# A change to a kernel

A Trainium2 kernel in Tile for eight cores. Each change is traced through the code before it is run; then its result is given, and at the end why.

## The inputs

From the reference program:

~~~python
D_MODEL = 1024
BATCH = 1
SEQ = 512
DEPTH = 1
GRID_W = 64
CTX_LEN = 256
D_CONV = 1024
CONV_WIDTH = 31
N_HEADS = 8
QK_NOPE = 128
QK_ROPE = 64
V_DIM = 128
Q_LORA = 384
KV_LORA = 256
ROPE_THETA = 10000.0
Q_BLOCK = 128
ATTN_SCALE = (QK_NOPE + QK_ROPE) ** -0.5
D_FF = ((8 * D_MODEL // 3 + 255) // 256) * 256
EPS = 1e-6
_OFF_Q = 2 * D_CONV
_OFF_KV = _OFF_Q + Q_LORA
_OFF_KR = _OFF_KV + KV_LORA
_OFF_GATE = _OFF_KR + QK_ROPE
D_IN = _OFF_GATE + 2 * D_MODEL
kernel_name = "hybrid_conformer_mla_dit_block"
_first_inputs = setup_float32
_narrow_inputs = setup_float32
~~~

The reference program's inputs, by name, type and shape, before any split over the cores:

~~~text
x: bfloat16 [1, 512, 1024]
c: bfloat16 [1, 1024]
ctx: bfloat16 [1, 256, 1024]
c_ctx: bfloat16 [1024]
w_mod: bfloat16 [1, 1024, 6144]
b_mod: bfloat16 [1, 6144]
g_mix: bfloat16 [1, 1024]
g_ffn: bfloat16 [1, 1024]
w_in: bfloat16 [1, 1024, 4800]
g_q: bfloat16 [1, 384]
g_kv: bfloat16 [1, 256]
w_uq: bfloat16 [1, 384, 1536]
w_ukv: bfloat16 [1, 256, 2048]
w_o_mla: bfloat16 [1, 1024, 1024]
w_dw: bfloat16 [1, 31, 1024]
b_dw: bfloat16 [1, 1024]
ln_g: bfloat16 [1, 1024]
ln_b: bfloat16 [1, 1024]
w_pw: bfloat16 [1, 1024, 1024]
w_out: bfloat16 [1, 1024, 1024]
w_13: bfloat16 [1, 1024, 5632]
w_2: bfloat16 [1, 2816, 1024]
g_final: bfloat16 [1024]
~~~

## The kernel

This version passes the check below.

~~~python
import numpy as np
import concourse.bass as bass
import concourse.tile as tile
from concourse import mybir
BF = mybir.dt.bfloat16
H = mybir.dt.float16
F32 = mybir.dt.float32
AF = mybir.ActivationFunctionType
OP = mybir.AluOpType
AX = mybir.AxisListType
G = [list(range(8))]
P = 128
EPS = 1e-6
SCALE = 192.0 ** -0.5
ALL = ("core_a", "core_b", "hbm")
def input_shard_spec():
    return {
        "x": (None, ("core_a", "core_b"), None), "ctx": (None, ("core_a", "core_b"), None),
        "b_dw": (None, ALL),
        "w_dw": (None, None, ALL), "w_uq": (None, None, ALL), "w_ukv": (None, None, ALL),
    }
def _tables():
    tok = np.arange(512)
    inv = 10000.0 ** (-np.arange(0, 32, 2, dtype=np.float64) / 32.0)
    ang = np.zeros((64, 512))
    sgn = np.zeros((64, 1))
    for i in range(64):
        pos = tok // 64 if i < 32 else tok % 64
        ang[i] = pos * inv[i % 16]
        sgn[i] = -1.0 if (i % 32) < 16 else 1.0
    cs = np.concatenate([np.cos(ang), np.sin(ang) * sgn], axis=0)
    perm = np.zeros((128, 128))
    for i in range(64):
        perm[i, i] = 1.0
        perm[i ^ 16, 64 + i] = 1.0
    dup = np.zeros((128, 128))
    for i in range(64):
        for a in (0, 64):
            for b in (0, 64):
                dup[a + i, b + i] = 1.0
    big = np.concatenate([np.eye(128), perm, dup, cs], axis=1).astype(np.float16)
    flags = np.zeros((8, 128, 4), np.float32)
    for r in range(8):
        m = 1.0 - r % 2
        flags[r, :, 0] = m
        flags[r, :, 1] = 1.0 - m
        flags[r, :, 2] = 1.0 / 384 if r % 2 == 0 else 1.0 / 256
    return big, flags.reshape(1024, 4)
def kernel(tc: tile.TileContext, ins: dict, outs: list) -> None:
    nc = tc.nc
    v, act, pe, gp, sp = nc.vector, nc.scalar, nc.tensor, nc.gpsimd, nc.sync
    from contextlib import ExitStack
    es = ExitStack()
    es.enter_context(nc.allow_non_contiguous_dma("strided weight slices"))
    es.enter_context(nc.allow_low_precision("16-bit activations"))
    big_np, flag_np = _tables()
    cdram = nc.inline_tensor(big_np, name="ctab")
    fdram = nc.inline_tensor(flag_np, name="ftab")
    pool = es.enter_context(tc.sbuf_pool(name="sb", bufs=1))
    share = {"wm01": "B", "h2E0": "B", "wag": "C", "h2E2": "C", "hxE": "A", "yE": "A",
             "wl": "E", "x1E": "E", "yn": "f0", "x2": "f0", "ye": "f1", "h2": "f1",
             "latEx": "L", "wm24": "L", "w2": "w2", "hE0": "kp", "hE1": "krr", "hE2": "kn", "hh0": "vv", "hh1": "xn", "hh2": "cn", "m1": "sg",
             "ot": "w_out", "accP": "m2", "accPb": "uc2", "tmp0": "f0", "tmp1": "f1", "tmp2": "xn", "tmp3": "cn", "riE": "ct", "h2E1": "xt", "yE": "w_pw", "x1b": "diag"}
    def T(shape, dt, name):
        return pool.tile(shape, dt, name=name, tag=share.get(name, name))
    def xchg(dst, src, stream, pat="R p f -> S p R f", a2a=False):
        with tc.collective(replica_groups=G, shared_outs=[dst], sems=1, stream=stream) as cc:
            (recv,) = cc.sems
            kw = {"rearrange" if a2a else "repeat": pat}
            inc = cc.remote_dma_broadcast_einops(dst, src, remote_sem=recv, **kw)
            cc.wait_inc(recv, inc, acquire=[dst])
    class Group:
        def __init__(self, outs, stream):
            self.cm = tc.collective(replica_groups=G, shared_outs=outs, sems=len(outs), stream=stream)
            self.cc = self.cm.__enter__()
            self.sems = list(self.cc.sems)
        def send(self, dst, src, pat="R p f -> S p R f", a2a=False):
            kw = {"rearrange" if a2a else "repeat": pat}
            sem = self.sems.pop(0)
            inc = self.cc.remote_dma_broadcast_einops(dst, src, remote_sem=sem, **kw)
            self.cc.wait_inc(sem, inc, acquire=[dst])
        def close(self):
            self.cm.__exit__(None, None, None)
    A2A = "R p S f -> S p R f"
    row = lambda ap: ap.flatten().rearrange("(a b) -> a b", b=P)
    ms = tc.manual_schedule(engines={mybir.EngineType.PE, mybir.EngineType.Activation, mybir.EngineType.DVE, mybir.EngineType.SP, mybir.EngineType.Pool})
    es.enter_context(ms)
    I32 = mybir.dt.int32
    epst = T([P, 1], F32, "epst")
    c2 = T([P, 2, 8], BF, "c2")
    xt = T([P, 1024], BF, "xt")
    ct = T([64, 1024], BF, "ct")
    ctab = T([P, 896], H, "ctab")
    vecA = T([61, P], BF, "vecA")
    vecC = T([64, P], BF, "vecC")
    fl = T([P, 4], F32, "fl")
    ident, perm, dup, csq = ctab[:, 0:P], ctab[0:64, P:2 * P], ctab[:, 2 * P:3 * P], ctab[:, 384:896]
    sp.dma_start(out=xt[:], in_=ins["x"][0])
    act.dma_start(out=c2[:, 0, :], in_=ins["c"][0].rearrange("(p k) -> p k", p=P))
    act.dma_start(out=c2[:, 1, :], in_=ins["c_ctx"][:].rearrange("(p k) -> p k", p=P))
    act.dma_start(out=ct[:], in_=ins["ctx"][0])
    act.preload_act_table_set("natural_log_exp_and_others")
    pid = sp.partition_id()
    c_id = pid % 2
    wmv = ins["w_mod"][0].rearrange("(p k) c -> p k c", p=P)
    winv = ins["w_in"][0].rearrange("(k p) c -> p k c", p=P)
    wm01 = T([P, 8, 256], BF, "wm01")
    sp.dma_start(out=wm01[:], in_=wmv[:, :, bass.ds(pid * 256, 256)])
    sp.dma_start(out=vecA[0:48, :], in_=row(ins["b_mod"][:, :]))
    sp.dma_start(out=vecA[48:56, :], in_=row(ins["g_mix"][:, :]))
    sp.dma_start(out=vecA[56:59, :], in_=row(ins["g_q"][:, :]))
    sp.dma_start(out=vecA[59:61, :], in_=row(ins["g_kv"][:, :]))
    sp.dma_start(out=fl[:], in_=fdram[bass.ds(pid * P, P), :])
    wl = T([P, 8, 384], BF, "wl")
    for k in (0, 2):
        sp.dma_start(out=wl[:, k:k + 2], in_=winv[:, k:k + 2, bass.ds(2048 + c_id * 384, 384)])
    v.memset(epst[:], EPS)
    ones = T([P, P], BF, "ones")
    v.memset(ones[:], 1.0)
    ss = T([P, 2], F32, "ss")
    rs = T([P, 2], F32, "rs")
    v.memset(ss[:], 1.0)
    gt = T([P, 3], F32, "gt")
    v.memset(gt[:], 1.0)
    up = T([P, 542], BF, "up")
    gp.memset(up[:], 0.0)
    kp = T([P, 768], H, "kp")
    gp.memset(kp[64:128, 512:768], 0.0)
    pidv = v.partition_id()
    tv = pidv // 2
    cv = pidv % 2
    def rsqrt(dst, src, scale):
        act.activation(dst, src, AF.Ln, scale=scale, bias=epst[:])
        act.activation(dst, dst, AF.Exp, scale=-0.5)
    wz = T([P, 512], BF, "wz")
    v.memset(wz[:], 0.0)
    def warm(n, tag):
        w = pp.tile([P, 512], F32, name="wrm", tag=tag, bufs=1)
        for _ in range(n):
            pe.matmul(w[:], wz[:, 0:P], wz[:], start=True, stop=True)
    psA = tc.psum_pool(name="psA", bufs=1)
    pp = psA.__enter__()
    small = lambda shape, dt, name: pp.tile(shape, dt, name=name, tag="small", bufs=1)
    xn = T([P, 1024], H, "xn")
    cn = T([64, 1024], H, "cn")
    ce = T([P, 16], F32, "ce")
    c2f = c2[:].rearrange("p j k -> p (j k)")
    v.tensor_scalar(ce[:], c2f, -80.0, None, OP.max)
    act.activation(ce[:], ce[:], AF.Exp, scale=-1.0)
    act.dma_start(out=ctab[:], in_=cdram[:, :])
    v.scalar_tensor_tensor(xn[:], xt[:], 1.0, xt[:], OP.mult, OP.mult, accum_out=ss[:, 0:1])
    act.activation(rs[:, 0:1], ss[:, 0:1], AF.Ln, scale=1.0 / 1024, bias=epst[:])
    act.activation(rs[:, 0:1], rs[:, 0:1], AF.Exp, scale=-0.5)
    v.tensor_scalar(ce[:], ce[:], 1.0, None, OP.add)
    v.reciprocal(ce[:], ce[:])
    sc = T([P, 8, 2], BF, "sc")
    v.tensor_tensor(sc[:].rearrange("p k j -> p j k"), ce[:].rearrange("p (j k) -> p j k", j=2), c2[:], OP.mult)
    act.activation(cn[:], ct[:], AF.Square, accum_out=ss[0:64, 1:2])
    act.activation(rs[:, 1:2], ss[:, 1:2], AF.Ln, scale=1.0 / 1024, bias=epst[:])
    act.activation(rs[:, 1:2], rs[:, 1:2], AF.Exp, scale=-0.5)
    v.tensor_scalar(xn[:], xt[:], rs[:, 0:1], None, OP.mult)
    v.tensor_copy(wl[0:1, 4, 0:1], xn[0:1, 0:1])
    sp.dma_start(out=wl[:, 4:8], in_=winv[:, 4:8, bass.ds(2048 + c_id * 384, 384)])
    wag = T([P, 2, 8, P], BF, "wag")
    for i in (1, 0):
        sp.dma_start(out=wag[:, i], in_=winv[:, :, bass.ds(i * 1024 + pid * P, P)])
    warm(4, "lp0")
    mp = small([P, 4], F32, "mp")
    for h in range(2):
        for k in range(8):
            pe.matmul(mp[:, 2 * h:2 * h + 2], wm01[:, k, h * P:(h + 1) * P], sc[:, k, :], start=(k == 0), stop=(k == 7))
    md = T([P, 4], F32, "md")
    v.tensor_copy(md[:], mp[:])
    mdE = T([P, 8, 4], F32, "mdE")
    xchg(mdE[:], md[:], "m")
    v.tensor_scalar(cn[:], ct[:], rs[0:64, 1:2], None, OP.mult)
    sp.dma_start(out=vecC[0:31, :], in_=ins["w_dw"][0])
    sp.dma_start(out=vecC[31:32, :], in_=ins["b_dw"][:, :])
    for i, n in enumerate(["g_ffn", "ln_g", "ln_b"]):
        act.dma_start(out=vecC[32 + 8 * i:40 + 8 * i, :], in_=row(ins[n][:, :]))
    act.dma_start(out=vecC[56:64, :], in_=row(ins["g_final"][:]))
    idb = T([P, P], BF, "idb")
    v.tensor_copy(idb[:], ident)
    xTp = [pp.tile([P, 4, P], H, name=f"xTp{i}") for i in range(2)]
    cTp = [pp.tile([P, 5 - 2 * i, 64], H, name=f"cTp{i}") for i in range(2)]
    for k in range(8):
        pe.transpose(xTp[k // 4][:, k % 4, :], xn[:, k * P:(k + 1) * P], ident)
    vpA = small([P, 61], BF, "vpA")
    pe.transpose(vpA[:], vecA[:], idb[0:61, 0:61])
    vA = T([P, 61], F32, "vA")
    v.tensor_copy(vA[:], vpA[:])
    warm(2, "lp1")
    for k in range(8):
        pe.transpose(cTp[k // 5][:, k % 5, :], cn[:, k * P:(k + 1) * P], ctab[0:64, 0:64])
    warm(2, "lp2")
    b1 = T([P, 8], F32, "b1")
    v.tensor_scalar(b1[:], vA[:, 8:16], 1.0, None, OP.add)
    mdv = mdE[:].rearrange("p r (h j) -> p (r h) j", h=2)
    bc2 = lambda ap: ap.unsqueeze(2).broadcast_to([P, 8, 2])
    tA = T([P, 8, 2], F32, "tA")
    tB = T([P, 8, 2], F32, "tB")
    v.tensor_tensor(tA[:], mdv[:, 8:16, :], bc2(b1[:]), OP.add)
    v.tensor_tensor(tB[:], mdv[:, 0:8, :], bc2(vA[:, 0:8]), OP.add)
    v.tensor_tensor(tA[:], tA[:], bc2(vA[:, 48:56]), OP.mult)
    wuq = T([P, 3, 192], BF, "wuq")
    wukv = T([P, 2, 256], BF, "wukv")
    hx = T([P, 8, 192], H, "hx")
    hxo = T([P, 512], H, "hxo")
    hxE = T([P, 8, 512], H, "hxE")
    wg = T([P, 8, 256], BF, "wg")
    mod_v = lambda out, src, k, j: v.tensor_scalar(out, src, tA[:, k, j:j + 1], tB[:, k, j:j + 1], OP.mult, OP.add)
    mod_a = lambda out, src, k, j: act.activation(out, src, AF.Identity, scale=tA[:, k, j:j + 1], bias=tB[:, k, j:j + 1])
    gr = Group([hxE[:, :, 0:256], hxE[:, :, 256:512]], "h")
    def own_half(i):
        v.tensor_copy(hxo[:, 256 * i:256 * i + 256].rearrange("p (k f) -> p k f", k=4), hx[:, 4 * i:4 * i + 4, bass.ds(cv * 64, 64)])
        gr.send(hxE[:, :, 256 * i:256 * i + 256], hxo[:, 256 * i:256 * i + 256])
    for k in range(4):
        mod_v(hx[:, k, 0:128], xTp[0][:, k, :], k, 0)
        mod_a(hx[:, 4 + k, 0:128], xTp[1][:, k, :], 4 + k, 0)
    own_half(0)
    for k in range(5):
        mod_v(hx[:, k, 128:192], cTp[0][:, k, :], k, 1)
        if k < 3:
            mod_a(hx[:, 5 + k, 128:192], cTp[1][:, k, :], 5 + k, 1)
        if k == 1:
            own_half(1)
    gr.close()
    for w in (wuq[0:1, 0, 0:1], wukv[0:1, 0, 0:1], wg[0:1, 0, 0:1]):
        v.tensor_copy(w, hxo[0:1, 511:512])
    sp.dma_start(out=wukv[:], in_=ins["w_ukv"][0].rearrange("(k p) c -> p k c", p=P))
    sp.dma_start(out=wuq[:], in_=ins["w_uq"][0].rearrange("(k p) c -> p k c", p=P))
    sp.dma_start(out=wg[:, 0:4], in_=winv[:, 0:4, bass.ds(2752 + pid * 256, 256)])
    gs = T([P, 3], F32, "gs")
    v.tensor_copy(gt[:, 0:2], vA[:, 59:61])
    v.tensor_scalar(gt[:], gt[:], fl[:, 1:2], None, OP.mult)
    v.scalar_tensor_tensor(gs[:], vA[:, 56:59], fl[:, 0:1], gt[:], OP.mult, OP.add)
    hxv = hxE[:].rearrange("p r (k f) -> p k r f", k=8)
    lps = [pp.tile([P, 192], F32, name=f"lp{j}", tag=f"lp{j}") for j in range(3)]
    for k in (0, 1, 5, 2, 6, 3, 4, 7):
        for j in range(3):
            pe.matmul(lps[j][:], wl[:, k, j * P:(j + 1) * P], hx[:, k, :], start=(k == 0), stop=(k == 7))
    xrp = pp.tile([P, 8, P], BF, name="xrp", tag="cTp1")
    for k in range(8):
        pe.transpose(xrp[:, k, :], xt[:, k * P:(k + 1) * P], idb[:])
    lsq = T([P, 3, 192], BF, "lsq")
    act.activation(lsq[:, 0, :], lps[0][:], AF.Square)
    act.activation(lsq[:, 1, :], lps[1][:], AF.Square)
    act.activation(lsq[:, 2, :], lps[2][:], AF.Square, scale=fl[:, 0:1])
    lsp = small([P, 192], F32, "lsp")
    for j in range(3):
        pe.matmul(lsp[:], ones[:], lsq[:, j, :], start=(j == 0), stop=(j == 2))
    lr = T([P, 192], F32, "lr")
    lrh = T([P, 192], H, "lrh")
    lr2 = T([P, 192], H, "lr2")
    act.activation(lr[:], lsp[:], AF.Ln, scale=fl[:, 2:3], bias=epst[:])
    act.activation(lrh[:], lr[:], AF.Exp, scale=-0.5)
    lg = T([P, 3, 192], H, "lg")
    for j in range(3):
        v.tensor_scalar(lg[:, j, :], lps[j][:], gs[:, j:j + 1], None, OP.mult)
    latx = T([P, 3, 128], H, "latx")
    latc = T([P, 3, 64], H, "latc")
    latEx = T([P, 8, 384], H, "latEx")
    latEc = T([P, 8, 192], H, "latEc")
    v.tensor_scalar(lr2[:], lrh[:], fl[:, 0:1], fl[:, 1:2], OP.mult, OP.add)
    gr = Group([latEx[:], latEc[:]], "l")
    for dst, e, c0, c1 in ((latx, latEx, 0, 128), (latc, latEc, 128, 192)):
        v.tensor_tensor(dst[:, 0:2, :], lg[:, 0:2, c0:c1], lrh[:, c0:c1].unsqueeze(1).broadcast_to([P, 2, c1 - c0]), OP.mult)
        v.tensor_tensor(dst[:, 2, :], lg[:, 2, c0:c1], lr2[:, c0:c1], OP.mult)
        gr.send(e[:], dst[:].rearrange("p j f -> p (j f)"))
    gr.close()
    us = T([P, 8, 128], BF, "us")
    attE = T([P, 8, 64], BF, "attE")
    gE = T([P, 8, 128], H, "gE")
    md2E = T([P, 32], F32, "md2E")
    gr = Group([us[:, :, 0:64], md2E[:].rearrange("p (r f) -> p r f", r=8), attE[:], gE[:]], "c")
    lvx = latEx[:].rearrange("p (t g) (j f) -> p g j t f", g=2, j=3)
    lvc = latEc[:].rearrange("p (t g) (j f) -> p g j t f", g=2, j=3)
    act.preload_act_table_set("exp_and_others")
    wsq = {n: T([P, 8, 1024], BF, n) for n in ("w_o_mla", "w_pw", "w_out")}
    wm24 = T([P, 8, 512], BF, "wm24")
    w13 = T([P, 8, 2, 352], BF, "w13")
    w2 = T([P, 8, 3, 512], BF, "w2")
    pieces = {"wg": (wg[0:1, 4, 0:1], wg[:, 4:8], winv[:, 4:8, bass.ds(2752 + pid * 256, 256)]),
              "m24a": (wm24[0:1, 0, 0:1], wm24[:, 0:4], wmv[:, 0:4, bass.ds(2048 + pid * 512, 512)]),
              "m24b": (wm24[0:1, 4, 0:1], wm24[:, 4:8], wmv[:, 4:8, bass.ds(2048 + pid * 512, 512)])}
    for a_, n in (("o", "w_o_mla"), ("p", "w_pw"), ("t", "w_out")):
        wv = ins[n][0].rearrange("(k p) c -> p k c", p=P)
        for i in range(4):
            pieces[f"{a_}{i}"] = (wsq[n][0:1, 2 * i, 0:1], wsq[n][:, 2 * i:2 * i + 2, :], wv[:, 2 * i:2 * i + 2, :])
    w13v = ins["w_13"][0].rearrange("(k p) (h c) -> p k h c", p=P, h=2)
    for i in range(2):
        for h in range(2):
            pieces[f"f{2 * i + h}"] = (w13[0:1, 4 * i, h, 0:1], w13[:, 4 * i:4 * i + 4, h, :],
                                      w13v[:, 4 * i:4 * i + 4, h, bass.ds(pid * 352, 352)])
    w2v = ins["w_2"][0].rearrange("(r f) c -> f r c", f=352)
    for m in range(3):
        n = P if m < 2 else 96
        for i in range(2):
            pieces[f"d{2 * m + i}"] = (w2[0:1, 4 * i, m, 0:1], w2[0:n, 4 * i:4 * i + 4, m, :],
                                      w2v[m * P:m * P + n, 4 * i:4 * i + 4, bass.ds(c_id * 512, 512)])
    def load(src, names):
        for n in names.split():
            g, dst, sr = pieces.pop(n)
            v.tensor_copy(g, src)
            sp.dma_start(out=dst, in_=sr)
    load(latc[0:1, 0, 0:1], "wg p0")
    xres = T([P, 8, 64], BF, "xres")
    v.tensor_copy(xres[:], xrp[:, :, bass.ds(cv * 64, 64)])
    gps = pp.tile([P, 512], F32, name="gps", tag="xTp0")
    aps = pp.tile([P, 512], F32, name="aps", tag="xTp1")
    sg = T([P, 512], F32, "sg")
    sgt = T([P, 8, 2, 64], H, "sgt")
    for w, p in ((wag[:, 1], gps), (wag[:, 0], aps)):
        for k in range(8):
            pe.matmul(p[:], w[:, k, :], hxv[:, k], start=(k == 0), stop=(k == 7))
        if p is gps:
            vpC = small([P, 64], BF, "vpC")
            pe.transpose(vpC[:], vecC[:], idb[0:64, 0:64])
            act.activation(sg[:], gps[:], AF.Tanh, scale=0.5)
    vC = T([P, 64], F32, "vC")
    v.tensor_copy(vC[:], vpC[:])
    hw = T([P, 31], F32, "hw")
    v.tensor_scalar(hw[:], vC[:, 0:31], 0.5, None, OP.mult)
    lnh = T([P, 16], F32, "lnh")
    v.tensor_scalar(lnh[:], vC[:, 40:56], 0.5, None, OP.mult)
    wur = T([P, 3, 128], BF, "wur")
    v.tensor_copy(wur[:, :, 0:64], wuq[:, :, 128:192])
    for s in range(2):
        for h in range(2):
            d0, s0 = 64 + s * 32 + h * 16, 128 + s * 32 + (1 - h) * 16
            v.tensor_copy(wur[:, :, d0:d0 + 16], wuq[:, :, s0:s0 + 16])
    diag = T([P, 31, P], BF, "diag")
    TA, TD = range(19, 27), range(27, 31)
    for j in range(19):
        if j % 3 == 2:
            act.activation(diag[:, j, :], idb[:], AF.Copy, scale=hw[:, j:j + 1])
        else:
            (gp if j % 3 == 0 and j < 12 else v).tensor_scalar(diag[:, j, :], idb[:], hw[:, j:j + 1], None, OP.mult)
    v.scalar_tensor_tensor(up[:, 15:527], sg[:], 1.0, aps[:], OP.add, OP.mult)
    psA.__exit__(None, None, None)
    psB = tc.psum_pool(name="psB", bufs=1, reuse_waits="tile")
    pp = psB.__enter__()
    PS = lambda: pp.tile([P, 512], F32, name="ps", tag="ps", bufs=2)
    PSS = lambda: pp.tile([P, 1024], F32, name="S", tag="S", bufs=2)
    accP = T([P, 512], F32, "accP")
    accPb = T([P, 512], BF, "accPb")
    tmps = [T([P, 512], F32, f"tmp{i}") for i in range(4)]
    def prod(i):
        j = TA[i]
        act.activation((accP if i == 0 else tmps[i % 4])[:], up[:, j:j + 512], AF.Copy, scale=hw[:, j:j + 1])
        if i:
            gp.tensor_tensor((accPb if i == 7 else accP)[:], accP[:], tmps[i % 4][:], OP.add)
    for i in range(3):
        prod(i)
    cps = []
    def conv(j0, j1):
        for j in range(j0, j1):
            pe.matmul(cps[0][:], diag[:, j, :], up[:, j:j + 512], start=(j == 0), stop=False)
    qn = T([P, 512], H, "qn")
    qr = T([P, 512], H, "qr")
    kn = T([P, 768], H, "kn")
    krr = T([P, 768], H, "krr")
    vv = T([P, 6, P], H, "vv")
    ckv = T([P, 2, 256], H, "ckv")
    p0 = PS()
    pe.matmul(p0[:], perm, lvx[0:64, 1, 2, :, :], start=True, stop=True)
    v.tensor_tensor(kp[:, 0:512], p0[:], csq, OP.mult)
    load(kp[0:1, 0:1], "p1")
    p3 = PS()
    for j in range(3):
        pe.matmul(p3[:], wur[:, j, :], lvx[:, 0, j, :, :], start=(j == 0), stop=(j == 2))
    v.scalar_tensor_tensor(qr[:], p3[:], SCALE, csq, OP.mult, OP.mult)
    v.tensor_copy(kp[0:64, 512:768].rearrange("p (t f) -> p t f", t=4), lvc[0:64, 1, 2, :, :])
    p1 = PSS()
    for j in range(2):
        pe.matmul(p1[:, 0:512], wukv[:, j, 0:128], lvx[:, 1, j, :, :], start=(j == 0), stop=(j == 1))
    for j in range(2):
        pe.matmul(p1[:, 512:768], wukv[:, j, 0:128], lvc[:, 1, j, :, :], start=(j == 0), stop=(j == 1))
    act.activation(kn[:], p1[:, 0:768], AF.Copy)
    prod(3)
    p5 = PSS()
    pe.matmul(p5[:, 0:512], dup, kp[:, 0:512], start=True, stop=True)
    pe.matmul(p5[:, 512:768], dup, kp[:, 512:768], start=True, stop=True)
    p2 = PS()
    for j in range(3):
        pe.matmul(p2[:], wuq[:, j, 0:128], lvx[:, 0, j, :, :], start=(j == 0), stop=(j == 2))
    act.activation(qn[:], p2[:], AF.Copy, scale=SCALE)
    v.tensor_copy(krr[:, 0:512], p5[:, 0:512])
    v.tensor_copy(krr[:, 512:768], p5[:, 512:768])
    v.tensor_copy(ckv[:].rearrange("p j (t f) -> p j t f", t=4), lvc[:, 1, 0:2, :, :])
    load(qr[0:1, 0:1], "p2 p3")
    cps.append(pp.tile([P, 512], F32, name="cp", tag="cp"))
    p6 = PSS()
    for t in range(6):
        for j in range(2):
            lhs = lvx[:, 1, j, t, :] if t < 4 else ckv[:, j, (t - 4) * P:(t - 3) * P]
            pe.matmul(p6[:, t * P:(t + 1) * P], lhs, wukv[:, j, 128:256], start=(j == 0), stop=(j == 1))
    act.activation(vv[:].rearrange("p t d -> p (t d)"), p6[:, 0:768], AF.Copy)
    gps2 = {}
    def gates(h, k0, k1):
        if k0 == 0:
            gps2[h] = pp.tile([P, 512], F32, name="gp", tag="cp") if h == 2 else PSS()
        for k in range(k0, k1):
            pe.matmul(gps2[h][:, 0:512], wg[:, k, h * P:(h + 1) * P], hxv[:, k], start=(k == 0), stop=(k == 7))
    def sigm(h):
        act.activation(sgt[:, :, h, :], gps2[h][:, 0:512].rearrange("p (s f) -> p s f", s=8), AF.Tanh, scale=0.5)
    accD = T([P, 512], F32, "accD")
    def tap(eng, acc, j, first):
        if first:
            eng.tensor_scalar(acc[:], up[:, j:j + 512], hw[:, j:j + 1], None, OP.mult)
        else:
            eng.scalar_tensor_tensor(acc[:], up[:, j:j + 512], hw[:, j:j + 1], acc[:], OP.mult, OP.add)
    att = T([P, 512], BF, "att")
    nm = T([P, 4], F32, "nm")
    sm = T([P, 4], F32, "sm")
    Ss, prs, pTs = {}, {}, {}
    def scores(t):
        qs = slice(t * P, (t + 1) * P)
        S = Ss[t] = PSS()
        for n0, n1 in ((0, 512), (512, 768)):
            pe.matmul(S[:, n0:n1], qn[:, qs], kn[:, n0:n1], start=True, stop=False)
            pe.matmul(S[:, n0:n1], qr[:, qs], krr[:, n0:n1], start=False, stop=True)
    def smax(t):
        v.reduce_max(nm[:, t:t + 1], Ss[t][:, 0:768], axis=AX.X, negate=True)
        prs[t] = pool.tile([P, 768], H, name="pr", tag="pr", bufs=3)
        act.activation(prs[t][:], Ss[t][:, 0:768], AF.Exp, bias=nm[:, t:t + 1], accum_out=sm[:, t:t + 1])
    def snorm(t):
        v.reciprocal(sm[:, t:t + 1], sm[:, t:t + 1])
        v.tensor_scalar(prs[t][:], prs[t][:], sm[:, t:t + 1], None, OP.mult)
    def trans(t):
        pT = pp.tile([P, 6, P], H, name="pT", tag="pT", bufs=1)
        for j in range(6):
            pe.transpose(pT[:, j, :], prs[t][:, j * P:(j + 1) * P], ident)
        pTs[t] = pool.tile([P, 6, P], H, name="pTs", tag="pTs", bufs=2)
        act.activation(pTs[t][:], pT[:], AF.Copy)
    def values(t):
        o = PS()
        for j in range(6):
            pe.matmul(o[:, 0:P], vv[:, j, :], pTs[t][:, j, :], start=(j == 0), stop=(j == 5))
        v.tensor_copy(att[:, t * P:(t + 1) * P], o[:, 0:P])
    B64 = lambda ap, n=8: ap.unsqueeze(1).broadcast_to([P, n, 64])
    K2 = [slice(0, 4), slice(4, 8)]
    uc = T([P, 512], BF, "uc")
    mean = T([P, 64], F32, "mean")
    msq = T([P, 64], F32, "msq")
    var = T([P, 64], F32, "var")
    rstd = T([P, 64], F32, "rstd")
    yn = T([P, 8, 64], F32, "yn")
    ye = T([P, 8, 64], F32, "ye")
    yv = T([P, 8, 64], BF, "yv")
    lnk = lambda c, i: lnh[:, c + 4 * i:c + 4 * i + 4].unsqueeze(2).broadcast_to([P, 4, 64])
    def ln_step(n, i):
        b, op = ((B64(rstd[:], 4), OP.mult), (lnk(0, i), OP.mult), (lnk(8, i), OP.add))[n]
        v.tensor_tensor(yn[:, K2[i]], yn[:, K2[i]], b, op)
    prod(4)
    scores(0)
    smax(0)
    scores(1)
    prod(5)
    load(nm[0:1, 0:1], "m24a")
    smax(1)
    load(nm[0:1, 1:2], "m24b")
    prod(6)
    conv(0, 6)
    tap(v, accD, TD[0], True)
    tap(v, accD, TD[1], False)
    scores(2)
    snorm(0)
    load(sm[0:1, 0:1], "o0")
    prod(7)
    act.preload_act_table_set("natural_log_exp_and_others")
    smax(2)
    conv(6, 11)
    trans(0)
    snorm(1)
    load(sm[0:1, 1:2], "o1")
    conv(11, 15)
    scores(3)
    tap(v, accD, TD[2], False)
    smax(3)
    tap(v, accD, TD[3], False)
    conv(15, 19)
    pe.matmul(cps[0][:], idb[:], accPb[:], start=False, stop=True)
    v.scalar_tensor_tensor(uc[:], cps[0][:], vC[:, 31:32], accD[:], OP.add, OP.add)
    gr.send(us[:, :, 0:64], uc[:].rearrange("p (s f) -> p s f", s=8), A2A, True)
    load(uc[0:1, 0:1], "o2 o3")
    trans(1)
    values(0)
    snorm(2)
    gates(0, 0, 4)
    values(1)
    trans(2)
    snorm(3)
    v.tensor_tensor(us[:, :, 64:128], us[:, :, 0:64], us[:, :, 0:64], OP.mult)
    load(us[0:1, 0, 64:65], "t0 t1 t2")
    stp = PS()
    for k in range(8):
        pe.matmul(stp[:, 0:128], ones[:], us[:, k, :], start=(k == 0), stop=(k == 7))
    v.tensor_scalar(mean[:], stp[:, 0:64], 1.0 / 1024, None, OP.mult)
    v.tensor_tensor(msq[:], mean[:], mean[:], OP.mult)
    v.scalar_tensor_tensor(var[:], stp[:, 64:128], 1.0 / 1024, msq[:], OP.mult, OP.subtract)
    v.tensor_scalar(var[:], var[:], 0.0, None, OP.max)
    for i in range(2):
        gp.tensor_tensor(yn[:, K2[i]], us[:, K2[i], 0:64], B64(mean[:], 4), OP.subtract)
    rsqrt(rstd[:], var[:], 1.0)
    gates(0, 4, 8)
    values(2)
    trans(3)
    act.preload_act_table_set("exp_and_others")
    gates(1, 0, 8)
    for n in range(3):
        for i in range(2):
            ln_step(n, i)
    values(3)
    gr.send(attE[:], att[:].rearrange("p (s f) -> p s f", s=8), A2A, True)
    sigm(0)
    for i in range(2):
        act.activation(ye[:, K2[i]], yn[:, K2[i]], AF.Tanh)
    sigm(1)
    gr.send(gE[:], sgt[:].rearrange("p s h f -> p s (h f)"), A2A, True)
    for i in range(2):
        v.scalar_tensor_tensor(yv[:, K2[i]], ye[:, K2[i]], 1.0, yn[:, K2[i]], OP.add, OP.mult)
    load(sgt[0:1, 7, 1, 63:64], "t3 f0 f1")
    act.preload_act_table_set("natural_log_exp_and_others")
    mp2 = PS()
    for q in range(4):
        for k in range(8):
            pe.matmul(mp2[:, q:q + 1], wm24[:, k, q * P:(q + 1) * P], sc[:, k, 0:1], start=(k == 0), stop=(k == 7))
    md2 = T([P, 4], F32, "md2")
    v.tensor_copy(md2[:], mp2[:, 0:4])
    gr.send(md2E[:].rearrange("p (r f) -> p r f", r=8), md2[:])
    gr.close()
    def proj(w, rhs, ms, alloc=None):
        p = (alloc or PS)()
        for i, m in enumerate(ms):
            for k in range(8):
                pe.matmul(p[:, i * 64:(i + 1) * 64], w[:, k, m * P:(m + 1) * P], rhs[:, k, :], start=(k == 0), stop=(k == 7))
        return p[:, 0:len(ms) * 64].rearrange("p (m f) -> p m f", f=64)
    gv = gE[:].rearrange("p r (h f) -> p (r h) f", h=2)
    m1 = T([P, 8, 64], F32, "m1")
    m2 = T([P, 8, 64], F32, "m2")
    mg = T([P, 8, 64], BF, "mg")
    yc = proj(wsq["w_pw"], yv, range(8), PSS)
    v.scalar_tensor_tensor(m2[:], gv[:, 0:8, :], 1.0, yc, OP.add, OP.mult)
    load(m2[0:1, 0, 0:1], "f2 f3")
    for k0, k1 in ((0, 4), (4, 6), (6, 8)):
        ks = slice(k0, k1)
        ym = proj(wsq["w_o_mla"], attE, range(k0, k1), PSS if k0 == 0 else PS)
        v.scalar_tensor_tensor(m1[:, ks], gv[:, 8 + k0:8 + k1, :], 1.0, ym, OP.add, OP.mult)
        v.tensor_tensor(mg[:, ks], m2[:, ks], m1[:, ks], OP.add)
    mod = T([P, 32], F32, "mod")
    v.tensor_tensor(mod[:], md2E[:], vA[:, 16:48], OP.add)
    mx2 = T([P, 8], F32, "mx2")
    v.tensor_scalar(mx2[:], mod[:, 0:8], 0.5, None, OP.mult)
    A2 = T([P, 8], F32, "A2")
    v.scalar_tensor_tensor(A2[:], mod[:, 16:24], 1.0, vC[:, 32:40], OP.add, OP.mult)
    x1 = T([P, 8, 64], F32, "x1")
    x1q = T([P, 8, 64], BF, "x1q")
    sh = T([P, 8], BF, "sh")
    v.tensor_copy(sh[:], mod[:, 8:16])
    QS = [(0, 4), (4, 6), (6, 8)]
    hb = [T([P, (k1 - k0) * 64], BF, f"hb{i}") for i, (k0, k1) in enumerate(QS)]
    h2E = [T([P, 8, (k1 - k0) * 64], BF, f"h2E{i}") for i, (k0, k1) in enumerate(QS)]
    riE = T([P, 8, 64], F32, "riE")
    gr = Group([e[:] for e in h2E] + [riE[:]], "x0")
    for i, (k0, k1) in enumerate(QS):
        n = k1 - k0
        xo = (PSS if i < 2 else PS)()
        pe.matmul(xo[:, 0:n * 64], wz[:, 0:P], wz[:, 0:n * 64], start=True, stop=False)
        for k in range(8):
            for m in range(k0, k1):
                pe.matmul(xo[:, (m - k0) * 64:(m - k0 + 1) * 64], wsq["w_out"][:, k, m * P:(m + 1) * P], mg[:, k, :], start=False, stop=(k == 7 and m == k1 - 1))
        for k in range(k0, k1):
            c = slice((k - k0) * 64, (k - k0 + 1) * 64)
            v.scalar_tensor_tensor(x1[:, k], xo[:, c], mx2[:, k:k + 1], xres[:, k], OP.mult, OP.add)
            act.activation(hb[i][:, c], x1[:, k], AF.Copy, scale=A2[:, k:k + 1])
        gr.send(h2E[i][:], hb[i][:])
    act.activation(x1q[:], x1[:], AF.Square)
    bw = pp.tile([P, 12], F32, name="bw", tag="cp")
    bwh = T([P, 12], F32, "bwh")
    bwS = T([P, 6], F32, "bwS")
    MC = [(0, 128), (128, 256), (256, 352)]
    for i in range(2):
        if i:
            warm(4, "pT")
        for m, (m0, m1_) in enumerate(MC):
            for h in range(2):
                c = 6 * i + 2 * m + h
                for k in range(4 * i, 4 * i + 4):
                    pe.matmul(bw[0:m1_ - m0, c:c + 1], w13[:, k, h, m0:m1_], sh[:, k:k + 1], start=(k % 4 == 0), stop=(k % 4 == 3))
    for m, (m0, m1_) in enumerate(MC):
        for c in (2 * m, 6 + 2 * m):
            v.tensor_copy(bwh[0:m1_ - m0, c:c + 2], bw[0:m1_ - m0, c:c + 2])
        v.tensor_tensor(bwS[0:m1_ - m0, 2 * m:2 * m + 2], bwh[0:m1_ - m0, 2 * m:2 * m + 2], bwh[0:m1_ - m0, 6 + 2 * m:8 + 2 * m], OP.add)
    warm(2, "pT")
    rp = PS()
    for k in range(8):
        pe.matmul(rp[:, 0:64], ones[:], x1q[:, k, :], start=(k == 0), stop=(k == 7))
    ri = T([P, 64], F32, "ri")
    rsqrt(ri[:], rp[:, 0:64], 1.0 / 1024)
    gr.send(riE[:], ri[:])
    gr.close()
    load(ri[0:1, 0:1], "d0 d1 d2 d3 d4 d5")
    x1b = T([P, 4, 2, 256], BF, "x1b")
    act.preload_act_table(AF.Silu)
    for t in range(4):
        act.activation(x1b[:, t].rearrange("p c f -> p (c f)"), x1[:].rearrange("p k f -> p (k f)"), AF.Copy)
    psB.__exit__(None, None, None)
    psC = tc.psum_pool(name="psC", bufs=1, reuse_waits="tile")
    pp = psC.__enter__()
    ab = [[pp.tile([P, 512], F32, name=f"ab{m}{h}", tag=f"b{2 * m + h}") for h in range(2)] for m in range(3)]
    rvs = [h2E[i][:].rearrange("p r (k f) -> p k r f", k=k1 - k0) for i, (k0, k1) in enumerate(QS)]
    for m, (m0, m1_) in enumerate(MC):
        for i in range(3):
            for h in range(2):
                for k in range(*QS[i]):
                    pe.matmul(ab[m][h][0:m1_ - m0, :], w13[:, k, h, m0:m1_], rvs[i][:, k - QS[i][0]],
                              start=(k == 0), stop=(k == 7))
    rif = riE[:].rearrange("p r f -> p (r f)")
    hE = [T([P, 8, 128], BF, f"hE{m}") for m in range(3)]
    x1E = T([P, 8, 256], BF, "x1E")
    gr = Group([hE[0][:], x1E[:], hE[1][:], hE[2][0:96]], "x1")
    for m, (m0, m1_) in enumerate(MC):
        n = m1_ - m0
        ta = pool.tile([P, 512], F32, name="ta", tag="accD", bufs=1)
        tb = pool.tile([P, 512], F32, name="tb", tag="m2", bufs=1)
        sa = pool.tile([P, 512], BF, name="sa", tag="sa", bufs=1)
        v.tensor_tensor(ta[0:n], ab[m][0][0:n, :], rif[0:n], OP.mult)
        v.tensor_tensor(tb[0:n], ab[m][1][0:n, :], rif[0:n], OP.mult)
        act.activation(sa[0:n], ta[0:n], AF.Silu, bias=bwS[0:n, 2 * m:2 * m + 1])
        hh = T([P, 4, 2, 128], BF, f"hh{m}")
        r4 = lambda ap: ap.rearrange("p (t f) -> p t f", t=4)
        v.scalar_tensor_tensor(hh[0:n, :, 0, :], r4(tb[0:n]), bwS[0:n, 2 * m + 1:2 * m + 2], r4(sa[0:n]), OP.add, OP.mult)
        v.tensor_copy(hh[0:n, :, 1, :], hh[0:n, :, 0, :])
        gr.send(hE[m][0:n], hh[0:n].rearrange("p t c f -> p (t c) f"), A2A, True)
        if m == 0:
            gr.send(x1E[:], x1b[:].rearrange("p t c f -> p (t c) f"), A2A, True)
        if m == 2:
            act.preload_act_table_set("natural_log_exp_and_others")
    gr.close()
    x1P = T([P, 2, 4, 64], BF, "x1P")
    v.tensor_copy(x1P[:].rearrange("p c k f -> p c (k f)"), x1E[:, bass.ds(2 * tv, 2), :])
    m5s = T([P, 4], F32, "m5s")
    gf = T([P, 4], F32, "gf")
    v.tensor_copy(m5s[:], mod[:, bass.ds(24 + 4 * cv, 4)])
    v.tensor_copy(gf[:], vC[:, bass.ds(56 + 4 * cv, 4)])
    z = [pp.tile([P, P], F32, name=f"z{j}", tag=f"b{j}") for j in range(4)]
    def down(j, m0, m1_):
        for m in range(m0, m1_):
            n = MC[m][1] - MC[m][0]
            for r in range(8):
                pe.matmul(z[j][:], w2[0:n, r, m, j * P:(j + 1) * P], hE[m][0:n, r, :],
                          start=(m == 0 and r == 0), stop=(m == 2 and r == 7))
    x2 = T([P, 4, P], F32, "x2")
    x2q = T([P, 4, P], BF, "x2q")
    yf = T([P, 4, P], BF, "yf")
    s1p = pp.tile([P, 1], F32, name="s1p", tag="s1p")
    yp = [pp.tile([P, n, P], BF, name=f"yp{i}", tag=t) for i, (n, t) in enumerate(((1, "yp"), (1, "b4"), (1, "b5"), (1, "b0")))]
    ys = T([P, 512], BF, "ys")
    yE = T([P, 8, 512], BF, "yE")
    s1 = T([P, 1], F32, "s1")
    s1E = T([P, 8, 1], F32, "s1E")
    gr = Group([*[yE[:, :, j * P:(j + 1) * P] for j in range(4)], s1E[:]], "x2")
    def resid(j):
        v.scalar_tensor_tensor(x2[:, j].rearrange("p (c f) -> p c f", c=2), z[j][:].rearrange("p (c f) -> p c f", c=2),
                               m5s[:, j:j + 1], x1P[:, :, j, :], OP.mult, OP.add)
        act.activation(yf[:, j], x2[:, j], AF.Copy, scale=gf[:, j:j + 1])
    def sums(j):
        act.activation(x2q[:, j], x2[:, j], AF.Square)
        pe.matmul(s1p[:], x2q[:, j], ones[:, 0:1], start=(j == 0), stop=(j == 3))
    def send(j):
        pe.transpose(yp[j][:, 0, :], yf[:, j], idb[:])
        v.tensor_copy(ys[:, j * P:(j + 1) * P], yp[j][:, 0, :])
        gr.send(yE[:, :, j * P:(j + 1) * P], ys[:, j * P:(j + 1) * P])
    for m in range(2):
        for j in range(4):
            down(j, m, m + 1)
    for j in range(4):
        down(j, 2, 3)
        resid(j)
        if j > 1:
            send(j - 2)
    send(2)
    send(3)
    for j in range(4):
        sums(j)
    act.activation(s1[:], s1p[:], AF.Copy)
    gr.send(s1E[:], s1[:])
    gr.close()
    fr = T([P, 4], F32, "fr")
    v.reduce_sum(fr[:], s1E[:].rearrange("p (t c) o -> p t (c o)", c=2), axis=AX.X)
    rsqrt(fr[:], fr[:], 1.0 / 1024)
    ot = T([P, 4, 1024], BF, "ot")
    ov = outs[0][0].rearrange("(t p) d -> p t d", p=P)
    half = [slice(0, 512), slice(512, 1024)]
    for t, c in ((0, half[0]), (3, half[0]), (0, half[1]), (3, half[1]), (1, slice(0, 1024)), (2, slice(0, 1024))):
        src = yE[:, 2 * t:2 * t + 2, :].rearrange("p c f -> p (c f)")
        if t == 3:
            act.activation(ot[:, t, c], src[:, c], AF.Copy, scale=fr[:, t:t + 1])
        else:
            v.tensor_scalar(ot[:, t, c], src[:, c], fr[:, t:t + 1], None, OP.mult)
    for t, c in ((0, half[0]), (0, half[1]), (1, slice(0, 1024)), (2, slice(0, 1024)), (3, slice(0, 1024))):
        (act if t == 3 else sp).dma_start(out=ov[:, t, c], in_=ot[:, t, c])
    psC.__exit__(None, None, None)
    es.close()
~~~

## The check

Each version is built for the chip and then run in the instruction-level simulator with its race detector on. The run must end, and the outputs must be finite and agree with the reference within bounds. A version can fail by a data race, a semaphore race, a deadlock, NaN or inf, wrong values, a read of memory that it has not written, or a refusal by the build. The simulator fills memory that was never written with NaN and refuses most reads of bytes that still belong to an earlier tile. Tile gives a tile its slot at its first write; tiles of one tag take their slots in the order in which the code first writes them, while other ready work may be reordered; a deadlock over slots is found when the kernel is built.

## Change 1, to the kernel above

~~~diff
--- before.py
+++ after.py
@@ -60,7 +60,7 @@
     share = {"wm01": "B", "h2E0": "B", "wag": "C", "h2E2": "C", "hxE": "A", "yE": "A",
              "wl": "E", "x1E": "E", "yn": "f0", "x2": "f0", "ye": "f1", "h2": "f1",
              "latEx": "L", "wm24": "L", "w2": "w2", "hE0": "kp", "hE1": "krr", "hE2": "kn", "hh0": "vv", "hh1": "xn", "hh2": "cn", "m1": "sg",
-             "ot": "w_out", "accP": "m2", "accPb": "uc2", "tmp0": "f0", "tmp1": "f1", "tmp2": "xn", "tmp3": "cn", "riE": "ct", "h2E1": "xt", "yE": "w_pw", "x1b": "diag"}
+             "ot": "w_out", "accP": "m2", "accPb": "uc2", "tmp0": "f0", "tmp1": "f1", "tmp2": "xn", "tmp3": "cn", "riE": "ct", "h2E1": "xt", "h2s": "w_o_mla", "yE": "w_pw", "x1b": "diag"}
     def T(shape, dt, name):
         return pool.tile(shape, dt, name=name, tag=share.get(name, name))
     def xchg(dst, src, stream, pat="R p f -> S p R f", a2a=False):
@@ -608,15 +608,22 @@
     psB.__exit__(None, None, None)
     psC = tc.psum_pool(name="psC", bufs=1, reuse_waits="tile")
     pp = psC.__enter__()
-    ab = [[pp.tile([P, 512], F32, name=f"ab{m}{h}", tag=f"b{2 * m + h}") for h in range(2)] for m in range(3)]
+    ab = {m: [pp.tile([P, 512], F32, name=f"ab{m}{h}", tag=f"b{2 * m + h}") for h in range(2)] for m in (2, 0, 1)}
     rvs = [h2E[i][:].rearrange("p r (k f) -> p k r f", k=k1 - k0) for i, (k0, k1) in enumerate(QS)]
+    h2s = T([P, 8, 8, 64], BF, "h2s")
     for m, (m0, m1_) in enumerate(MC):
-        for i in range(3):
-            for h in range(2):
-                for k in range(*QS[i]):
-                    pe.matmul(ab[m][h][0:m1_ - m0, :], w13[:, k, h, m0:m1_], rvs[i][:, k - QS[i][0]],
-                              start=(k == 0), stop=(k == 7))
+        steps = [(h, k) for h in range(2) for k in range(8)] if m == 2 else [(h, k) for i in range(3) for h in range(2) for k in range(*QS[i])]
+        for h, k in steps:
+            i = (k >= 4) + (k >= 6)
+            pe.matmul(ab[m][h][0:m1_ - m0, :], w13[:, k, h, m0:m1_], h2s[:, k] if m == 2 else rvs[i][:, k - QS[i][0]],
+                      start=(k == 0), stop=(k == 7))
     rif = riE[:].rearrange("p r f -> p (r f)")
+    def scaled(eng, ks):
+        for k in ks:
+            i = (k >= 4) + (k >= 6)
+            eng.tensor_tensor(h2s[:, k], rvs[i][:, k - QS[i][0]], riE[:], OP.mult)
+    scaled(v, (0, 1))
+    scaled(gp, (4, 5, 6, 7))
     hE = [T([P, 8, 128], BF, f"hE{m}") for m in range(3)]
     x1E = T([P, 8, 256], BF, "x1E")
     gr = Group([hE[0][:], x1E[:], hE[1][:], hE[2][0:96]], "x1")
@@ -625,15 +632,19 @@
         ta = pool.tile([P, 512], F32, name="ta", tag="accD", bufs=1)
         tb = pool.tile([P, 512], F32, name="tb", tag="m2", bufs=1)
         sa = pool.tile([P, 512], BF, name="sa", tag="sa", bufs=1)
-        v.tensor_tensor(ta[0:n], ab[m][0][0:n, :], rif[0:n], OP.mult)
-        v.tensor_tensor(tb[0:n], ab[m][1][0:n, :], rif[0:n], OP.mult)
-        act.activation(sa[0:n], ta[0:n], AF.Silu, bias=bwS[0:n, 2 * m:2 * m + 1])
+        if m < 2:
+            v.tensor_tensor(ta[0:n], ab[m][0][0:n, :], rif[0:n], OP.mult)
+            v.tensor_tensor(tb[0:n], ab[m][1][0:n, :], rif[0:n], OP.mult)
+        else:
+            ta, tb = ab[m]
+        act.activation(sa[0:n], ta[0:n, :], AF.Silu, bias=bwS[0:n, 2 * m:2 * m + 1])
         hh = T([P, 4, 2, 128], BF, f"hh{m}")
         r4 = lambda ap: ap.rearrange("p (t f) -> p t f", t=4)
-        v.scalar_tensor_tensor(hh[0:n, :, 0, :], r4(tb[0:n]), bwS[0:n, 2 * m + 1:2 * m + 2], r4(sa[0:n]), OP.add, OP.mult)
+        v.scalar_tensor_tensor(hh[0:n, :, 0, :], r4(tb[0:n, :]), bwS[0:n, 2 * m + 1:2 * m + 2], r4(sa[0:n]), OP.add, OP.mult)
         v.tensor_copy(hh[0:n, :, 1, :], hh[0:n, :, 0, :])
         gr.send(hE[m][0:n], hh[0:n].rearrange("p t c f -> p (t c) f"), A2A, True)
         if m == 0:
+            scaled(v, (2, 3))
             gr.send(x1E[:], x1b[:].rearrange("p t c f -> p (t c) f"), A2A, True)
         if m == 2:
             act.preload_act_table_set("natural_log_exp_and_others")
~~~

### Trace

1. Hunks in order.
 - `share` gains `"h2s": "w_o_mla"`, so a new tile joins the tag of the `w_o_mla` weights.
 - `ab` becomes a dictionary built in the order 2, 0, 1; tags are still `b0` to `b5` in `psC`.
 - `h2s = T([P, 8, 8, 64], BF, "h2s")` is new.
 - The up-projection loop walks `steps`; for m = 2 the moving operand is `h2s[:, k]` in place of `rvs`.
 - `scaled` is new and is called as `scaled(v, (0, 1))`, `scaled(gp, (4, 5, 6, 7))`, and `scaled(v, (2, 3))` inside the m = 0 trip of the later loop.
 - The later loop skips the multiplies by `rif` for m = 2 and takes `ta, tb = ab[m]` straight from PSUM.

2. Space and the tag. `w_o_mla` is [P, 8, 1024] bf16, 8·1024·2 = 16384 bytes per partition. `h2s` is 8·8·64·2 = 8192 bytes. The slot is sized to the larger, so nothing grows. The earlier tile's last readers are the three `proj(wsq["w_o_mla"], attE, ...)` calls. They sit before `mg` is complete, well before `psC`, so the slot can be handed over after them. No name in the printed code reads `wsq["w_o_mla"]` later.

3. PSUM tags. `ab[2]` has tags `b4` and `b5`, `ab[0]` has `b0` and `b1`, `ab[1]` has `b2` and `b3`. Each is [P, 512] fp32, 2 KiB, one bank. With `s1p` and `yp` that gives 8 tags in 8 banks. `z[0..3]` reuse `b0` to `b3`, and `yp[1..3]` reuse `b4`, `b5`, `b0`. Dictionary order alters which bank each tag may be given, but not the count. The indexing `ab[m][h]` works on the dictionary for m in 0, 1, 2.

4. The matmul order for m = 0 and m = 1. `steps` unrolls to i = 0: h = 0, k = 0..3, then h = 1, k = 0..3; i = 1: k = 4, 5 for each h; i = 2: k = 6, 7 for each h. `i = (k >= 4) + (k >= 6)` gives 0 for k = 3, 1 for k = 5, 2 for k = 7, and `k - QS[i][0]` gives 3, 1, 1. This is the old order and the old operands. Each h has its own bank, with start at k = 0 and stop at k = 7.

5. The matmul order for m = 2. First trip: h = 0, k = 0, `pe.matmul(ab[2][0][0:96, :], w13[:, 0, 0, 256:352], h2s[:, 0], start=True)`. Middle trip: h = 0, k = 7, stop. Last trip: h = 1, k = 7 reading `h2s[:, 7]`. The operand [P, 8, 64] gives 512 columns, contraction is 128, output is 96 partitions by 512. The shapes agree and one bank holds the result.

6. Who writes `h2s[:, 0]` before that first trip? The text between `h2s = T(...)` and the loop contains nothing that touches `h2s`. The only writer in the kernel is `eng.tensor_tensor(h2s[:, k], rvs[i][:, k - QS[i][0]], riE[:], OP.mult)` inside `scaled`. Its `def` stands after the whole `for m, (m0, m1_) in enumerate(MC)` loop, behind `rif = ...`. The first call, `scaled(v, (0, 1))`, follows it. So all 16 matmuls of m = 2 are traced while `h2s` has no writer.

7. Could the later writes still be ordered ahead of these reads? Dependencies come from the access history in the order of the trace: a read depends on writes already recorded, and a later write depends on the read. The 16 reads record no writer. `scaled(v, (0, 1))`, `scaled(gp, (4, 5, 6, 7))` and `scaled(v, (2, 3))` are then recorded as writes after reads, so each is placed behind the m = 2 matmuls that read its block. The manual schedule covers PE, DVE and Pool among its engines, and no printed line adds an edge from `scaled` back to the matmuls. The order is thus the reverse of what the arithmetic needs, for k = 0 through k = 7 alike.

8. What do the reads find? The slot is given at the first write, and here that write lies behind the reads, so `h2s` owns no written bytes when PE takes h = 0, k = 0. The bytes under the tag are `w_o_mla` weights, belonging to the earlier tile. Either form is a read of bytes the tile never wrote, and the simulator refuses this rather than returning the weights as numbers. An alternative outcome is that the builder stops because the slot waits on a write that waits on the read; the printed lines do not decide how it treats a first access that is a read. Wrong values would need the stale bytes to be accepted, which the check rules out.

9. The remaining accesses of `scaled`. For k = 5, i = 1, the operand is `rvs[1][:, 1]`, shape [P, 8, 64]; `riE` is [P, 8, 64] fp32 and `h2s[:, 5]` is [P, 8, 64] bf16. All lie in SBUF, so GpSimd may take k = 4..7; the Trainium skill's PSUM page bars that engine only from PSUM. `riE` is filled by `gr.send(riE[:], ri[:])` and acquired before `gr.close()`. The two engines write disjoint k blocks, so no overlap arises between them.

10. The m = 2 epilogue. `act.activation(sa[0:96], ta[0:96, :], AF.Silu, bias=...)` reads PSUM fp32, which ScalarE may do. `v.scalar_tensor_tensor` takes `tb` from PSUM and `sa` from SBUF, so there is a single PSUM tensor input. The skill's PSUM page says a second such input would be read as zeros, and none is present. `ta` and `tb` are different banks, `b4` and `b5`. Dropping the `rif` multiply is algebraically sound, since the factor sits on the columns of the moving operand. For m < 2 the tiles `ta` and `tb` are still SBUF tiles, and `ta[0:n, :]` is the same region as before.

11. Weighing. Space, banks, shapes, engine rules and the scaling algebra hold. The fault is the placement of `scaled` after the loop that consumes `h2s`: sixteen matmuls read it with no earlier writer, and this is certain on every schedule. The forecast is a refused read of memory that the tile has not written, with a build-time cycle over the slot as the less likely form.

Verdict before the run: it reads memory that it has not written, or goes out of bounds (chance of passing: 3 in 100).

### Result

The version read memory that it had not written, or went out of bounds.

~~~text
concourse.bass_interp.WorkerFailure: Worker process crashed during simulation: 1 (exit code 1), 2 (exit code 1), 5 (exit code 1), 6 (exit code 1), 8 (exit code 1)
Worker 1 raised RuntimeError: Attempt to read data for sbuf tensor h2s_1137 (id: 122) accessed memory that's potentially conflicting with
- w_o_mla_359 (line 65, id: 55)
(The other workers' errors are in this exception's `raised`, and on stderr.)
~~~

## Trying a fix

Step 6 found this fault: `h2s_1137` (id 122) is the tile read without a traced writer, and `w_o_mla_359` (line 65, id 55) is the earlier tile holding its bytes. The m = 2 matmuls must be traced after all three `scaled` calls, `scaled(v, (2, 3))` included.

~~~diff
--- before.py
+++ after.py
@@ -612,5 +612,6 @@
     rvs = [h2E[i][:].rearrange("p r (k f) -> p k r f", k=k1 - k0) for i, (k0, k1) in enumerate(QS)]
     h2s = T([P, 8, 8, 64], BF, "h2s")
-    for m, (m0, m1_) in enumerate(MC):
+    def up_proj(m):
+        m0, m1_ = MC[m]
         steps = [(h, k) for h in range(2) for k in range(8)] if m == 2 else [(h, k) for i in range(3) for h in range(2) for k in range(*QS[i])]
         for h, k in steps:
@@ -618,4 +619,6 @@
             pe.matmul(ab[m][h][0:m1_ - m0, :], w13[:, k, h, m0:m1_], h2s[:, k] if m == 2 else rvs[i][:, k - QS[i][0]],
                       start=(k == 0), stop=(k == 7))
+    up_proj(0)
+    up_proj(1)
     rif = riE[:].rearrange("p r f -> p (r f)")
     def scaled(eng, ks):
@@ -646,4 +649,5 @@
         if m == 0:
             scaled(v, (2, 3))
+            up_proj(2)
             gr.send(x1E[:], x1b[:].rearrange("p t c f -> p (t c) f"), A2A, True)
         if m == 2:
~~~

All eight blocks of `h2s` now have a recorded writer before the sixteen m = 2 matmuls. PE still runs m = 0, 1, 2; DVE's m = 0 epilogue needs only `ab[0]`, so no cycle arises. Space and the eight banks stay as they were. The remaining risks are the handover of the `w_o_mla` slot, the new bank order in `psC` and one more bf16 rounding in a third of the hidden columns, all of which look small. Chance of passing: 86 in 100.

The patched version passed the check.

The run confirms that the slot handover, the bank order in `psC` and the extra rounding pass in simulation; the patched version was not run on a chip. The patch cures the fault and gives up no part of the change, since the m = 2 matmuls still read `h2s`, and `up_proj(2)` comes directly after the last `scaled` call. One number in the forecast is false: "a third of the hidden columns" is 96 of 352, about 27 in 100.

## Why change 1 failed

The deciding rule is the stated check: most reads of bytes that still belong to an earlier tile are refused, and the m = 2 matmuls' read of `h2s` is one of them. Before the change the m = 2 matmuls read `rvs`, views of the `h2E` tiles, whose arrivals had been declared before the loop.

By the code a chip would be harmed (not run): the third chunk of the feed-forward would be multiplied with leftover weights instead of scaled activations.

The trace in hindsight. The forecast of the trace was right, and steps 6 and 8 decided it.

Step 8 left a build-time slot cycle open without printed lines to decide it; the result settles that the program was built and the read refused in simulation. The patched version keeps the reuse of the slot, the GpSimd writes and the PSUM operands examined in steps 2, 9 and 10, and passes the simulator check with them.

To carry over. When a change gives a loop a new staging tile, find the call that writes each block and confirm that it is issued before the first read; a helper defined or called after the loop orders its writes behind the reads.
